# A change to a kernel

A Trainium2 kernel in Tile. Each change is traced through the code before it is run; then its result is given, and at the end why.

## The inputs

From the reference program:

~~~python
D_MODEL = 2048
BATCH = 1
SEQ = 256
DEPTH = 1
CHUNK = 64
Q_BLOCK = 128
ROPE_THETA = 10000.0
NORM_EPS = 1e-6
N_HEADS = 16
N_KV_HEADS = 4
HEAD_DIM = 128
ATTN_WIDTH = N_HEADS * HEAD_DIM
KV_WIDTH = N_KV_HEADS * HEAD_DIM
TOPK_MAX = 256
N_IDX_HEADS = 16
IDX_DIM = 64
SSM_EXPAND = 2
SSM_WIDTH = SSM_EXPAND * D_MODEL
SSM_HEAD_DIM = 64
SSM_HEADS = SSM_WIDTH // SSM_HEAD_DIM
SSM_GROUPS = 8
SSM_STATE = 128
CONV_WIDTH = 4
CONV_CH = SSM_WIDTH + 2 * SSM_GROUPS * SSM_STATE
D_FF = -(-8 * D_MODEL // (3 * 256)) * 256
IN_SIZES = (ATTN_WIDTH, KV_WIDTH, KV_WIDTH, N_IDX_HEADS * IDX_DIM, IDX_DIM, N_IDX_HEADS, SSM_WIDTH, CONV_CH, SSM_HEADS)
IN_COLS = sum(IN_SIZES)
kernel_name = 'hybrid_dsa_ssd_block'
_drawn_inputs = setup_inputs
def setup_inputs(seed: int = 0) -> dict:
    key = jax.random.key(seed)
    ks = jax.random.split(key, 20)
    f32 = jnp.float32
    L = DEPTH
    def nrm(k, shape, fan_in):
        return jax.random.normal(k, shape, f32) * (fan_in ** -0.5)
    def gain(k, shape):
        return 1.0 + 0.02 * jax.random.normal(k, shape, f32)
    dt0 = jnp.exp(jax.random.uniform(ks[8], (L, SSM_HEADS), f32, minval=math.log(1e-3), maxval=math.log(1e-1)))
    return {
        'x': jax.random.normal(ks[0], (BATCH, SEQ, D_MODEL), f32),
        'w_in': nrm(ks[1], (L, D_MODEL, IN_COLS), D_MODEL),
        'w_gate': nrm(ks[2], (L, D_MODEL, 2 * D_MODEL), D_MODEL),
        'w_attn_branch': nrm(ks[3], (L, ATTN_WIDTH, D_MODEL), ATTN_WIDTH),
        'w_ssm_branch': nrm(ks[4], (L, SSM_WIDTH, D_MODEL), SSM_WIDTH),
        'w_out': nrm(ks[5], (L, D_MODEL, D_MODEL), D_MODEL),
        'conv_w': nrm(ks[6], (L, CONV_WIDTH, CONV_CH), CONV_WIDTH),
        'conv_b': 0.02 * jax.random.normal(ks[7], (L, CONV_CH), f32),
        'dt_bias': dt0 + jnp.log(-jnp.expm1(-dt0)),
        'a_log': jnp.log(jax.random.uniform(ks[9], (L, SSM_HEADS), f32, minval=1.0, maxval=16.0)),
        'd_skip': 1.0 + 0.1 * jax.random.normal(ks[10], (L, SSM_HEADS), f32),
        'g_ssm_norm': gain(ks[11], (L, SSM_WIDTH)),
        'g_mix': gain(ks[12], (L, D_MODEL)),
        'g_ffn': gain(ks[13], (L, D_MODEL)),
        'w_ffn_in': nrm(ks[14], (L, D_MODEL, 2 * D_FF), D_MODEL),
        'w_ffn_out': nrm(ks[15], (L, D_FF, D_MODEL), D_FF),
        'g_final': gain(ks[16], (D_MODEL,)),
    }
def setup_inputs(seed=0):
    import zlib
    import numpy as np
    out = dict(_drawn_inputs(seed))
    spreads = {}
    factors = {'conv_b': 3.793, 'g_ssm_norm': 5.338, 'g_ffn': 4.174, 'g_final': 2.904}
    for name, (base, spread) in spreads.items():
        noise = np.random.default_rng([zlib.crc32(name.encode()), seed]).standard_normal(out[name].shape)
        drawn = base * np.exp(spread * noise) if base else spread * noise
        out[name] = __import__('jax').numpy.asarray(drawn.astype(out[name].dtype))
    for name, factor in factors.items():
        out[name] = (out[name] * factor).astype(out[name].dtype)
    return out
~~~

## The kernel

This version passes the check below. Parts that the changes do not touch are left out, as marked.

~~~python
import math
from contextlib import ExitStack, nullcontext
import concourse.bass as bass
import concourse.tile as tile
from concourse import mybir
from concourse._compat import with_exitstack
F32 = mybir.dt.float32
F32R = mybir.dt.float32r
AF = mybir.ActivationFunctionType
ALU = mybir.AluOpType
AX = mybir.AxisListType
P = 128
S = 256
T = S // P
D = 2048
KT = D // P
HD = 128
# ... lines 18 to 23 left out
GROUPS = 8
SH = 64
HPG = SH // GROUPS
# ... lines 27 to 33 left out
QUADS = (1, 1, 1, 0)
C_GM = 0
# ... lines 36 to 41 left out
K_ID = 0
# ... lines 43 to 52 left out
def hybrid_block(ctx, tc, xt, x, consts, cols, heads, gfin, w_a, w_i, w_m, w_g, w_ab, w_sb, w_o, w_f1, w_f2, out):
    nc = tc.nc
    cp = ctx.enter_context(tc.tile_pool(name="cp", bufs=1))
    wraw = ctx.enter_context(tc.tile_pool(name="wraw", bufs=3))
    whi = ctx.enter_context(tc.tile_pool(name="whi", bufs=4))
    wlo = ctx.enter_context(tc.tile_pool(name="wlo", bufs=4))
    big = ctx.enter_context(tc.tile_pool(name="big", bufs=11))
    mid = ctx.enter_context(tc.tile_pool(name="mid", bufs=8))
    ev = ctx.enter_context(tc.tile_pool(name="ev", bufs=2))
    sm = ctx.enter_context(tc.tile_pool(name="sm", bufs=2))
# ... lines 63 to 71 stand in the diff
        uid[0] += 1
        return f"{s}_{uid[0]}"
    def big_t(shape, dt=F32, name="b"):
        return big.tile(shape, dt, tag="s8", name=nm(name))
    def mid_t(shape, dt=F32, name="m"):
        return mid.tile(shape, dt, tag="s4", name=nm(name))
    def ev_t(shape, name):
        return ev.tile(shape, F32, tag="ev", name=nm(name))
    def tr_t(shape, name="tr"):
        return trp.tile(shape, F32, tag="tr", name=nm(name))
    def sd_t(shape, name="sd"):
        return trp.tile(shape, F32, tag="tr", name=nm(name))
# ... lines 84 to 89 left out
    def job_of(steps):
        job = [0, steps]
        jobs.append(job)
        advance(job)
        return job
    def tick(n):
        for job in list(jobs):
            job[0] -= n
            while job[0] <= 0 and job in jobs:
                advance(job)
    def finish(job):
        while job in jobs:
            advance(job)
    PRE = 3000
    hi_ops = []
    xt_sb = [big_t([P, 8, S], name="xt") for _ in range(2)]
# ... lines 106 to 112 left out
    ident = kc[:, K_ID : K_ID + P]
# ... lines 114 to 117 left out
    def ccol(base, i):
        return colp[:, base + i : base + i + 1]
# ... lines 120 to 135 left out
    xtra = []
    turn = [0]
    def hl_tiles():
        turn[0] += 1
        if xtra and turn[0] % 5 == 0:
            return xtra[0].tile([P, 1024], F32R, tag="hi", name=nm("hi")), xtra[0].tile([P, 1024], F32R, tag="lo", name=nm("lo"))
        return whi.tile([P, 1024], F32R, tag="hi", name=nm("hi")), wlo.tile([P, 1024], F32R, tag="lo", name=nm("lo"))
    def gemm(w, first, widths, nk, lhs, before=None, late=0):
        W, two = sum(widths), len(widths) == 2
        per = 1 if two else 2
        cuts = [(sum(widths[:i]), n) for i, n in enumerate(widths)]
        ps = [[], []]
# ... lines 148 to 150 left out
                ps[t] = [mm.tile([P, 512], F32, tag="mm", name=nm("mm"))[:, :n] for n in widths]
# ... lines 152 to 164 left out
                raw = wraw.tile([P, 4, 512], F32, tag="raw", name=nm("raw"))
# ... lines 166 to 204 left out
    def split(dst_hi, dst_lo, src, g=None):
        if g is None:
            nc.scalar.activation(dst_hi, src, AF.Copy)
            nc.vector.tensor_tensor(dst_lo, src, dst_hi.bitcast(F32), ALU.subtract)
        else:
            nc.scalar.activation(dst_hi, src, AF.Copy, scale=g)
            nc.vector.scalar_tensor_tensor(dst_lo, src, g, dst_hi.bitcast(F32), ALU.mult, ALU.subtract)
    def trans_split(src, dst_hi, dst_lo):
        for h in range(2):
            tp = tr_t([P, 2, S])
            for c in range(2):
                for t in range(T):
                    o = (2 * h + c) * P
                    nc.tensor.transpose(tp[:, c, t * P : (t + 1) * P], src(t, o), ident)
# ... lines 219 to 226 stand in the diff
        else:
            ks = (4 * c, 4 * c + 4)
        with tc.high_priority(PRE):
            load_xt(*ks)
# ... lines 231 to 238 stand in the diff
            return hi[i][:, j, t * P : (t + 1) * P], lo[i][:, j, t * P : (t + 1) * P]
        return f
    def lhs_quads(tiles):
        def f(k, t):
# ... lines 243 to 249 stand in the diff
        warm = sd_t([P, 512], name="warm")
        nc.tensor.matmul(warm, wz[:, :P], wz, start=True, stop=True)
    ps_a = gemm(w_a, 0, (400,), KT, lhs_u, u_chunk)[0]
    with tc.issue_after(hi_ops[-1].ins):
# ... lines 254 to 260 left out
    def rs(t):
        return rstd[:, t : t + 1]
    rope = smx.tile([P, 384], F32, tag="rope", bufs=1, name="rope")
    def rope_apply(dst, src, t, nh, half):
        cb, sb = (0, 128) if half == 64 else (256, 320)
        ct = rope[:, cb + t * half : cb + (t + 1) * half].unsqueeze(1)
        st = rope[:, sb + t * half : sb + (t + 1) * half].unsqueeze(1)
        tmp = smx.tile([P, 512], F32, tag="rtmp", name=nm("rtmp"))
        n = nh * 2 * half
        tv = tmp[:, :n].rearrange("p (h two d) -> p h two d", two=2, d=half)
        sv = src.rearrange("p (h two d) -> p h two d", two=2, d=half)
        dv = dst.rearrange("p (h two d) -> p h two d", two=2, d=half)
        sb_ = st.broadcast_to([P, nh, half])
        nc.vector.tensor_tensor(
            dst.rearrange("p (a d) -> p a d", d=half), src.rearrange("p (a d) -> p a d", d=half),
            ct.broadcast_to([P, 2 * nh, half]), ALU.mult,
        )
        nc.vector.tensor_tensor(tv[:, :, 0, :], sv[:, :, 1, :], sb_, ALU.mult)
        nc.vector.tensor_tensor(tv[:, :, 1, :], sv[:, :, 0, :], sb_, ALU.mult)
        nc.vector.tensor_tensor(dv[:, :, 0, :], dv[:, :, 0, :], tv[:, :, 0, :], ALU.subtract)
        nc.vector.tensor_tensor(dv[:, :, 1, :], dv[:, :, 1, :], tv[:, :, 1, :], ALU.add)
    widx = smx.tile([P, T, NIDX], F32, tag="widx", bufs=1, name="widx")
    dcols = cp.tile([P, 5, SH], F32, name="dcols")
# ... lines 284 to 289 left out
    def index_pairs(tok, npair, h0):
        for pr in range(npair):
# ... lines 292 to 301 stand in the diff
                tt = slice(t * P, (t + 1) * P)
# ... lines 303 to 324 stand in the diff
        for t in range(T):
            for i in range(2):
                nc.tensor.matmul(sqp[:, t : t + 1], part[:, i, t * P : (t + 1) * P], onec, start=(i == 0), stop=(i == 1))
        with tc.high_priority(PRE):
# ... lines 329 to 338 left out
        dl, e1, rest = wk0[:SH, 384:640], wk0[:SH, 640:896], wk0[:SH, 896:1024]
        r1, r2, ones, ea = wk1[:SH, 0:256], wk1[:SH, 256:512], wk1[:SH, 512:640], wk1[:SH, 640:641]
# ... lines 341 to 348 left out
        tp = tr_t([P, S])
# ... lines 350 to 353 left out
        nc.scalar.activation(e1, e1, AF.Exp, scale=-1.0)
# ... lines 355 to 363 left out
        nc.vector.tensor_scalar(e1, e1, 2.0, None, ALU.mult)
        nc.vector.scalar_tensor_tensor(r1, dl, 0.0, e1, ALU.max, ALU.add)
        nc.vector.tensor_scalar(r2, r1, ea, -1.0, ALU.mult, ALU.mult)
        nc.vector.memset(ones, 1.0)
# ... lines 368 to 373 stand in the diff
        tp = tr_t([P, S])
        for t in range(T):
            nc.tensor.transpose(tp[:, t * P : (t + 1) * P], kdup[:, t, :], ident)
        nc.vector.tensor_copy(kbd[0:64, 0, :], tp[0:64, :])
        nc.vector.tensor_copy(kbd[64:128, 1, :], tp[64:128, :])
        split(kbd_h, kbd_l, kbd)
        yield 24
# ... lines 381 to 401 stand in the diff
                nc.scalar.activation(a, tp[:, c, :], AF.Identity, scale=ccol(C_CW, 3 * 48 + ch), bias=ccol(C_CB, ch))
                for j in (2, 1, 0):
                    d = 3 - j
                    nc.vector.scalar_tensor_tensor(
# ... lines 406 to 445 stand in the diff
        nc.tensor.matmul(cps[:, 0:S], bT[:, g, 0:P], cT[:, g, :], start=True, stop=True)
        nc.tensor.matmul(cps[:, S:384], bT[:, g, P:S], cT[:, g, P:S], start=True, stop=True)
        cbm = smx.tile([P, 384], F32, tag="cbm", name=nm("cbm"))
        nc.vector.tensor_tensor(cbm[:, 0:P], cps[:, 0:P], tri, ALU.mult)
# ... lines 450 to 460 stand in the diff
            acum_d[g * HPG : (g + 1) * HPG, :].rearrange("h s -> (h s)").partition_broadcast(P),
        )
        yield 6
        cbm = ssm_scores(g)
# ... lines 465 to 471 stand in the diff
            tp = tr_t([P, 512])
            for c in range(4):
                nc.tensor.transpose(tp[:, c * P : (c + 1) * P], xs[:, c, t * P : (t + 1) * P], ident)
            nc.vector.tensor_tensor(
# ... lines 476 to 493 stand in the diff
                    for c in range(2):
                        hh = 2 * m + c
                        h = 4 * q + hh
# ... lines 497 to 500 left out
            for m in range(2):
                k = 2 * q + m
# ... lines 503 to 509 stand in the diff
            tp = tr_t([P, 2, S])
# ... lines 511 to 527 stand in the diff
            nc.tensor.matmul(sqp[:, t : t + 1], part[:, t * P : (t + 1) * P], onec, start=True, stop=True)
        sq = sm.tile([P, T], F32, tag="ssq", name=nm("ssq"))
        nc.vector.tensor_copy(sq, sqp)
        res.extend((rstd_of(sq, 512, "rsg"), yh, yl))
    def ssm_out(g, job, res):
        finish(job)
        r, yh, yl = res
        for nb in range(0, 4, 2):
            ps = gemm(w_sb, 4 * g + nb, (512, 512), 4, lambda k, t: (yh[:, k, t * P : (t + 1) * P], yl[:, k, t * P : (t + 1) * P]))
            for t in range(T):
                for n in range(2):
                    a = acc[t][:, (nb + n) * 512 : (nb + n + 1) * 512]
                    if g == 0:
                        nc.scalar.activation(a, ps[n][t], AF.Copy, scale=r[:, t : t + 1])
                    else:
# ... lines 543 to 551 stand in the diff
    finish(index)
    def heads_T(tok, dst):
        for h in range(2):
            tp = tr_t([P, 2, S])
            for c in range(2):
                for t in range(T):
                    o = (2 * h + c) * P
                    nc.tensor.transpose(tp[:, c, t * P : (t + 1) * P], tok[:, t, o : o + P], ident)
            nc.scalar.activation(dst[:, 2 * h : 2 * h + 2, :], tp, AF.Copy)
# ... lines 561 to 592 stand in the diff
                    nc.tensor.matmul(
                        lg[:, c, :n], qT[:, 2 * hp + c, t * P : (t + 1) * P], kTt[:, j, :n], start=True, stop=True
                    )
                nc.vector.scalar_tensor_tensor(
# ... lines 597 to 602 stand in the diff
            for h in range(4):
                nc.scalar.activation(
                    sc[:, h, :n], sc[:, h, :n], AF.Exp, bias=mx[:, h : h + 1], accum_out=den[:, h : h + 1]
                )
            nc.vector.reciprocal(den, den)
# ... lines 608 to 647 stand in the diff
        m = [big_t([P, 2, 4, S], F32R, name="mT") for _ in range(2)]
        mT.extend(m)
        for t in range(T):
# ... lines 651 to 658 stand in the diff
            yield 12
    for nb in range(0, 4, 2):
        made.append(job_of(merge_steps(nb, gemm(w_ab, 4 * nb, (512, 512), KT, lhs_ya))))
    def quad_steps(q, ops):
        f = big_t([P, 16, P], name="opf")
        for h in range(2):
            tp = tr_t([P, 2, S])
# ... lines 666 to 676 left out
        sub = lambda o, a, b: nc.vector.tensor_tensor(o, a, b, ALU.subtract)
        pairs = f[:, 0:8, :].rearrange("p (k t) n -> p k t n", t=T)
# ... lines 679 to 692 left out
        def get(i):
            if i < 8:
                return a[:, 0, i, :], a[:, 1, i, :]
            if i < 12:
# ... lines 697 to 731 stand in the diff
        return lhs_all(k, t)
    h_sb = [big_t([P, D], name="h") for _ in range(T)]
# ... lines 734 to 736 left out
    def out_steps(nb, ps, xr, behind, wait):
# ... lines 738 to 743 left out
        yield wait
# ... lines 745 to 747 left out
    for nb in range(0, 4, 2):
# ... lines 749 to 752 left out
        ps = gemm(w_o, 4 * nb, (512, 512), KT, lhs_m)
        if nb == 2:
            ahead = fetch(w_f1, 0, QUADS[0])
        quads_made = job_of(out_steps(nb, ps, xr, ahead["last"] if nb == 2 else None, 24 if nb == 2 else 36))
# ... lines 757 to 762 left out
    nc.vector.tensor_copy(rstd2, rstd_of(ssq2, D, "rs0"))
    def op_of(q, i):
# ... lines 765 to 828 stand in the diff
        for h in range(2):
            yield waits[h]
            tp = tr_t([P, 2, S])
# ... lines 832 to 848 left out
        def get(i):
            if i < 8:
                return a[:, 0, i, :], a[:, 1, i, :]
            j = {8: 0, 9: 1, 12: 2}[i]
            for (eh, el), o, n in ext:
                if o <= j < o + n:
                    return eh[:, j - o, :], el[:, j - o, :]
        made.append(get)
    def pair(p, seven, ext, waits):
        ps = block7(w_f1, 8 * p, QUADS, op_of, ahead if p == 0 else None)
        xa, xb = ev_t([P, T, 512], "xa"), ev_t([P, T, 512], "xb")
        x1, x2, x3, x4 = xa[:, 0, :], xa[:, 1, :], xb[:, 0, :], xb[:, 1, :]
        r0, r1 = rstd2[:, 0:1], rstd2[:, 1:2]
        add = lambda o, i, b: nc.vector.tensor_tensor(o, ps[i], b, ALU.add)
# ... lines 863 to 876 left out
        return job_of(act_steps(lambda t, o: (x2, x3)[t][:, o : o + P], seven, ext, waits, made)), made
    def act_of(act, i):
        job, made = act
# ... lines 880 to 904 left out
    first = 0
    for p0, p1, quads in PAIR_GROUPS:
# ... lines 907 to 930 left out
        for nb in (0, 2, 3):
# ... lines 932 to 948 left out
        for nb in range(4):
# ... lines 950 to 955 left out
def _layout(inp):
# ... lines 957 to 959 left out
    def pack(w, cols, k0=0, k1=None):
# ... lines 961 to 966 left out
    wg, wab, wsb, wo = f("w_gate")[0], f("w_attn_branch")[0], f("w_ssm_branch")[0], f("w_out")[0]
# ... lines 968 to 975 left out
    for dim, cb, sb in ((HD, K_CA, K_SA), (IDX, K_CI, K_SI)):
        inv = np.float32(10000.0) ** (-np.arange(0, dim, 2, dtype=np.float32) / np.float32(dim))
        ang = tok[:, None] * inv[None, :].astype(np.float32)
        for base, tab in ((cb, np.cos(ang)), (sb, np.sin(ang))):
            cst[:, base : base + dim] = tab.reshape(T, P, dim // 2).transpose(1, 0, 2).reshape(P, dim)
    qpos = np.arange(P)
    for t, base in ((0, K_V0), (1, K_V1)):
# ... lines 983 to 992 left out
    def pack2(n0, n1):
        b = np.concatenate([n0, n1], axis=1)
        n = b.shape[1]
# ... lines 996 to 1001 stand in the diff
    u_cols = lambda s: w_in[:, s : s + 512]
    pairs = [(u_cols(12368), u_cols(12880)), (u_cols(13392), u_cols(13904))]
# ... lines 1004 to 1021 stand in the diff
        pack7(wf2[512 * p0 : 512 * p1, b : b + 512], wf2[512 * p0 : 512 * p1, b + 512 : b + 1024], quads)
        for p0, p1, quads in PAIR_GROUPS if quads is not None for b in range(0, D, 1024)
    ] + [pack2(*(wf2[512 * PAIR_GROUPS[-1][0] :, s : s + 512] for s in (0, 512)))]
      + [pack(wf2, (s, s + 512), 512 * PAIR_GROUPS[-1][0], DFF) for s in (1024, 1536)])
    return a
def kernel(**inputs):
    import numpy as _np
    import concourse.bacc as _bacc
# ... lines 1030 to 1036 stand in the diff
        args.append(nc.dram_tensor(f"in_{name}_dram", a.shape, _mybir.dt.from_np(a.dtype), kind="ExternalInput").ap())
    args.append(nc.dram_tensor("out_0_dram", (S, D), _mybir.dt.float32, kind="ExternalOutput").ap())
    with _tile.TileContext(nc, schedule_with_timeline_sim=True) as tc:
# ... lines 1040 to 1042 left out
~~~

## The check

Each version is built for the chip and then run in the instruction-level simulator with its race detector on. The run must end, and the outputs must be finite and agree with the reference within bounds. A version can fail by a data race, a semaphore race, a deadlock, NaN or inf, wrong values, a read of memory that it has not written, or a refusal by the build. The simulator fills memory that was never written with NaN and refuses most reads of bytes that still belong to an earlier tile. Tile gives a tile its slot at its first write; tiles of one tag take their slots in the order in which the code first writes them, while other ready work may be reordered; a deadlock over slots is found when the kernel is built.

## Change 1, to the kernel above

~~~diff
--- before.py
+++ after.py
@@ -63,9 +63,9 @@
     smx_ctx = ctx.enter_context(ExitStack())
     smx = smx_ctx.enter_context(tc.tile_pool(name="smx", bufs=2))
     dp = ctx.enter_context(tc.tile_pool(name="dp", bufs=1, space=bass.MemoryType.DRAM))
-    pctx = ctx.enter_context(ExitStack())
-    mm = pctx.enter_context(tc.tile_pool(name="mm", bufs=6, space=bass.MemoryType.PSUM))
-    trp = pctx.enter_context(tc.tile_pool(name="trp", bufs=2, space=bass.MemoryType.PSUM))
+    uop = smx_ctx.enter_context(tc.tile_pool(name="uop", bufs=1))
+    mm = ctx.enter_context(tc.tile_pool(name="mm", bufs=7, space=bass.MemoryType.PSUM, reuse_waits="tile"))
+    trp = ctx.enter_context(tc.tile_pool(name="trp", bufs=1, space=bass.MemoryType.PSUM, reuse_waits="tile"))
     ctx.enter_context(tc.manual_schedule(engines={mybir.EngineType.PE}))
     uid = [0]
     def nm(s):
@@ -219,8 +219,9 @@
             split(dst_hi[:, 2 * h : 2 * h + 2, :], dst_lo[:, 2 * h : 2 * h + 2, :], tp)
             if h == 0:
                 yield 18
-    u_hi = [big_t([P, 8, S], F32R, name="uh") for _ in range(2)]
-    u_lo = [big_t([P, 8, S], F32R, name="ul") for _ in range(2)]
+    ua = [big_t([P, 2, 8, P], F32R, name="ua") for _ in range(4)]
+    def xt_of(k):
+        return xt_sb[k // 8][:, k % 8, :]
     def u_chunk(c, part=0):
         if c == 0:
             ks = (0, 2) if part == 0 else (2, 4)
@@ -231,8 +232,12 @@
             if c == 0 and part == 0:
                 nc.scalar.dma_start(colp[:, C_GM : C_GM + KT], cols[:, C_GM : C_GM + KT])
             for k in range(*ks):
-                i, j = divmod(k, 8)
-                split(u_hi[i][:, j, :], u_lo[i][:, j, :], xt_sb[i][:, j, :], ccol(C_GM, k))
+                q, j = divmod(k, 4)
+                hi, lo = (ua[q][:, i, 2 * j : 2 * j + 2, :].rearrange("p t n -> p (t n)") for i in range(2))
+                split(hi, lo, xt_of(k), ccol(C_GM, k))
+    def lhs_u(k, t):
+        q, j = divmod(k, 4)
+        return ua[q][:, 0, 2 * j + t, :], ua[q][:, 1, 2 * j + t, :]
     def lhs_of(hi, lo):
         def f(k, t):
             i, j = divmod(k, 8)
@@ -243,7 +248,6 @@
             a = tiles[k // 4]
             return a[:, 0, k % 4, t * P : (t + 1) * P], a[:, 1, k % 4, t * P : (t + 1) * P]
         return f
-    lhs_u = lhs_of(u_hi, u_lo)
     wz = cp.tile([P, 512], mybir.dt.bfloat16, name="wz")
     nc.vector.memset(wz, 0.0)
     for i in range(9):
@@ -292,10 +296,10 @@
             tq = tr_t([P, S])
             for t in range(T):
                 nc.tensor.transpose(tq[:, t * P : (t + 1) * P], tok[:, t, pr * P : (pr + 1) * P], ident)
-            qh = smx.tile([P, S], F32R, tag="qih", name=nm("qih"))
-            ql = smx.tile([P, S], F32R, tag="qil", name=nm("qil"))
+            tmp = mid_t([P, 2, S], F32R, name="qtmp")
+            qh, ql = tmp[:, 0, :], tmp[:, 1, :]
             split(qh, ql, tq)
-            yield 12
+            yield 10
             for t in range(T):
                 n = P * (t + 1)
                 dots = sd_t([P, 2, S])
@@ -303,22 +307,24 @@
                 nc.tensor.matmul(dots[:, :, :n], qh[:, tt], kbd_h[:, :, :n], start=True, stop=False)
                 nc.tensor.matmul(dots[:, :, :n], qh[:, tt], kbd_l[:, :, :n], start=False, stop=False)
                 nc.tensor.matmul(dots[:, :, :n], ql[:, tt], kbd_h[:, :, :n], start=False, stop=True)
-                rl = smx.tile([P, 2, S], F32, tag="relu", name=nm("relu"))
+                rl = smx.tile([P, 2, S], F32, tag="rtmp", name=nm("relu"))
                 nc.scalar.activation(rl[:, :, :n], dots[:, :, :n], AF.Relu)
                 for hh in range(2):
                     h = h0 + 2 * pr + hh
                     prev = isc[t] if seen[t] else inits[t]
                     nc.vector.scalar_tensor_tensor(isc[t], rl[:, hh, :n], widx[:, t, h : h + 1], prev, ALU.mult, ALU.add)
                     seen[t] = True
-                yield 12
+                yield 10
     def head_steps():
         xsq = [big_t([P, 8, S], name="xsq") for _ in range(2)]
-        part = smx.tile([P, 2, S], F32, tag="relu", name="part")
+        part = smx.tile([P, 2, S], F32, tag="rtmp", name="part")
         yield 30
         for i in range(2):
             with tc.issue_after(hi_ops[-1].ins):
                 nc.scalar.activation(xsq[i], xt_sb[i], AF.Square)
-            nc.vector.tensor_reduce(part[:, i, :], xsq[i].rearrange("p k s -> p s k"), AX.X, ALU.add)
+            for n in (4, 2):
+                nc.vector.tensor_tensor(xsq[i][:, :n, :], xsq[i][:, :n, :], xsq[i][:, n : 2 * n, :], ALU.add)
+            nc.vector.tensor_tensor(part[:, i, :], xsq[i][:, 0, :], xsq[i][:, 1, :], ALU.add)
             yield 12
         yield 30
         sqp = sd_t([P, T])
@@ -368,6 +374,7 @@
         for t in range(T):
             nc.vector.tensor_tensor_scan(dl[:, t * P : (t + 1) * P], ones, r2[:, t * P : (t + 1) * P], 0.0, ALU.mult, ALU.add)
         nc.vector.tensor_scalar(rest, dl[:, 0:P], -1.0, dl[:, P - 1 : P], ALU.mult, ALU.add)
+        nc.vector.tensor_scalar(r2, dl, -1.0, None, ALU.mult)
         nc.gpsimd.dma_start(acum_d, dl)
         kbd = mid_t([P, 2, S], name="kbd")
         nc.gpsimd.memset(kbd, 0.0)
@@ -381,21 +388,20 @@
         yield from index_pairs(qi_a, 2, 12)
         yield 48
         tp = tr_t([P, 5, SH])
-        for i, src in enumerate((r1[:, 0:P], r1[:, P:S], dl[:, 0:P], dl[:, P:S], rest)):
+        for i, src in enumerate((r1[:, 0:P], r1[:, P:S], r2[:, 0:P], r2[:, P:S], rest)):
             nc.tensor.transpose(tp[:, i, :], src, ident[:SH, :SH])
         nc.vector.tensor_copy(dcols, tp)
-    def conv_take(ps):
-        xk = ev_t([P, T, 512], "xk")
-        for t in range(T):
-            nc.scalar.activation(xk[:, t, :], ps[t], AF.Copy, scale=rs(t))
-        return xk
+    def scaled(v):
+        for t in range(T):
+            nc.scalar.activation(v[t], v[t], AF.Copy, scale=rs(t))
+        return v
     def conv_steps(xk, cb, dst):
         for h in range(2):
             tp = tr_t([P, 2, S])
             for c in range(2):
                 for t in range(T):
                     o = (2 * h + c) * P
-                    nc.tensor.transpose(tp[:, c, t * P : (t + 1) * P], xk[:, t, o : o + P], ident)
+                    nc.tensor.transpose(tp[:, c, t * P : (t + 1) * P], xk[t][:, o : o + P], ident)
             for c in range(2):
                 ch = cb * 4 + 2 * h + c
                 a = dst[:, 2 * h + c, :]
@@ -406,40 +412,183 @@
                         a[:, d:], tp[:, c, : S - d], ccol(C_CW, j * 48 + ch), a[:, d:], ALU.mult, ALU.add
                     )
             if h == 0:
-                yield 12
+                yield 24
         nc.scalar.activation(dst, dst, AF.Silu)
-    def convs(ps, cb, dst):
-        xk = [conv_take(p) for p in ps]
-        yield 18
-        for i in range(2):
-            yield from conv_steps(xk[i], cb + i, dst[:, 4 * i : 4 * i + 4, :])
+    def convs(v, cb, dst):
+        for n in range(2):
+            scaled(v[n])
+        yield 24
+        for n in range(2):
+            yield from conv_steps(v[n], cb + n, dst[:, 4 * n : 4 * n + 4, :])
             yield 24
+    def halves(raw, cuts):
+        out = {}
+        for i, n in cuts:
+            hi, lo = (v[:, : n * 512] for v in hl_tiles())
+            src = raw[:, i : i + n, :].rearrange("p k n -> p (k n)")
+            hi_ops.append(nc.scalar.activation(hi, src, AF.Copy))
+            nc.vector.tensor_tensor(lo, src, hi.bitcast(F32), ALU.subtract)
+            for j in range(n):
+                out[i + j] = hi[:, j * 512 : (j + 1) * 512], lo[:, j * 512 : (j + 1) * 512]
+        return out
+    nts = [0]
+    def fetch(w, i, seven):
+        with tc.high_priority(PRE):
+            raw = wraw.tile([P, 4, 512], F32, tag="raw", name=nm("raw"))
+            nc.sync.dma_start(raw.rearrange("p k n -> p (k n)"), w[i])
+            if not seven:
+                return halves(raw, ((0, 2), (2, 2)))
+            b = halves(raw, ((0, 2),))
+            nts[0] += 1
+            ta = mid_t([P, 2, 512], name="ta")
+            tb = xtra[0].tile([P, 2, 512], F32, tag="tb", name=nm("tb")) if xtra and nts[0] % 2 else mid_t([P, 2, 512], name="tb")
+            nc.vector.tensor_tensor(ta, raw[:, 2:4, :], raw[:, 1:3, :], ALU.subtract)
+            nc.vector.tensor_tensor(tb[:, 0, :], raw[:, 3, :], ta[:, 0, :], ALU.subtract)
+            b["last"] = nc.vector.tensor_tensor(tb[:, 1, :], raw[:, 0, :], tb[:, 0, :], ALU.subtract)
+            for base, t in ((6, tb), (4, ta)):
+                for j, v in halves(t, ((0, 2),)).items():
+                    b[base + j] = v
+            b.update(halves(raw, ((3, 1),)))
+            return b
+    def block7(w, first, quads, get, ahead=None, after=None, order=None):
+        n7 = sum(quads)
+        n1 = 4 * len(quads) - 2 * n7
+        left = {i: 3 * n7 for i in (1, 6, 7)}
+        left.update({i: 3 * (n7 + n1) for i in (2, 3, 4, 5)})
+        if after is not None:
+            left[5], left[8] = 3 * n7, 3 * n1
+        ps = {}
+        def prods(a, *uses):
+            ah, al = a
+            begun = set()
+            for i, b in uses:
+                if i not in ps:
+                    if i == 8:
+                        finish(after)
+                    ps[i] = tr_t([P, 512], "p8") if i == 8 else mm.tile([P, 512], F32, tag="mm", name=nm(f"p{i}"))
+                    begun.add(i)
+            for x, part in ((ah, 0), (ah, 1), (al, 0)):
+                for i, b in uses:
+                    left[i] -= 1
+                    nc.tensor.matmul(ps[i], x, b[part], start=i in begun, stop=left[i] == 0)
+                    begun.discard(i)
+            tick(3 * len(uses))
+        if order is None:
+            order = [(q, part) for q in range(len(quads)) for part in range(2)]
+            if after is not None:
+                order[1:3] = order[2:0:-1]
+        for q, part in order:
+            seven = quads[q] and part == 0
+            if q == part == 0 and ahead is not None:
+                b = ahead
+            else:
+                b = fetch(w, first + 2 * q + part, seven)
+            if seven:
+                prods(get(q, 0), (1, b[1]))
+                prods(get(q, 2), (2, b[0]))
+                prods(get(q, 9), (6, b[6]))
+                prods(get(q, 3), (4, b[7]))
+                prods(get(q, 1), (7, b[5]))
+                prods(get(q, 8), (5, b[4]))
+                prods(get(q, 12), (3, b[3]))
+                continue
+            k0 = 4 if quads[q] else 4 * part
+            d0 = 10 if quads[q] else 8 + 2 * part
+            for k in range(2):
+                a1, a2 = get(q, k0 + 2 * k), get(q, k0 + 2 * k + 1)
+                b0, b1 = b[2 * k], b[2 * k + 1]
+                if after is not None:
+                    prods(a1, (2, b0), (3, b1))
+                    prods(a2, (4, b0), (8, b1))
+                else:
+                    prods(a1, (2, b0))
+                    prods(a2, (4, b0), (5, b1))
+                    prods(get(q, d0 + k), (3, b1))
+        return ps
+    def merged(ps, alloc=ev_t):
+        xa, xb = alloc([P, T, 512], name="xa"), alloc([P, T, 512], name="xb")
+        x1, x2, x3, x4 = xa[:, 0, :], xa[:, 1, :], xb[:, 0, :], xb[:, 1, :]
+        add = lambda o, i, b: nc.vector.tensor_tensor(o, ps[i], b, ALU.add)
+        with tc.high_priority(2 * PRE):
+            nc.scalar.activation(x1, ps[1], AF.Copy)
+            add(x2, 6, x1)
+            add(x3, 7, x2)
+            add(x1, 2, x1)
+            add(x4, 4, x3)
+            add(x2, 5, x2)
+            add(x3, 5, x3)
+            add(x2, 3, x2)
+        return (x1, x4), (x2, x3)
+    us = uop.tile([P, 3, 2, 3, P], F32R, name="us")
+    ud = uop.tile([P, 2, 10, P], F32R, name="ud")
+    swaps = []
+    def operand_steps():
+        yield 60
+        for q in (3, 0, 1, 2):
+            f = big_t([P, 16, P], name="uf")
+            for k in range(4):
+                o = f[:, 2 * k : 2 * k + 2, :].rearrange("p t n -> p (t n)")
+                nc.scalar.activation(o, xt_of(4 * q + k), AF.Copy, scale=ccol(C_GM, 4 * q + k))
+            pairs = f[:, 0:8, :].rearrange("p (k t) n -> p k t n", t=T)
+            sub = lambda o, a, b: nc.vector.tensor_tensor(o, a, b, ALU.subtract)
+            if QUADS[q]:
+                nc.vector.tensor_tensor(f[:, 8, :], f[:, 1, :], f[:, 3, :], ALU.add)
+                sub(f[:, 9, :], f[:, 8, :], f[:, 0, :])
+                sub(f[:, 10, :], f[:, 2, :], f[:, 9, :])
+                sub(f[:, 11:13, :], pairs[:, 2:4, 0, :], pairs[:, 2:4, 1, :])
+                sub(f[:, 13, :], f[:, 0, :], f[:, 1, :])
+                split(us[:, q, 0], us[:, q, 1], f[:, 8:11, :])
+                split(ud[:, 0, 4 + 2 * q : 6 + 2 * q, :], ud[:, 1, 4 + 2 * q : 6 + 2 * q, :], f[:, 11:13, :])
+                swaps.append((ua[q], f[:, 13, :]))
+            else:
+                sub(f[:, 8:12, :], pairs[:, :, 0, :], pairs[:, :, 1, :])
+                split(ud[:, 0, 0:4, :], ud[:, 1, 0:4, :], f[:, 8:12, :])
+            yield 24
+    def op_u(q, i):
+        if i < 8:
+            return ua[q][:, 0, i, :], ua[q][:, 1, i, :]
+        if i in (8, 9, 12) and QUADS[q]:
+            j = {8: 0, 9: 1, 12: 2}[i]
+            return us[:, q, 0, j, :], us[:, q, 1, j, :]
+        j = 2 * q + i - 6 if QUADS[q] else i - 8
+        return ud[:, 0, j, :], ud[:, 1, j, :]
     head = job_of(head_steps())
-    bT = big_t([P, 8, S], name="bT")
-    cT = big_t([P, 8, S], name="cT")
+    operands = job_of(operand_steps())
+    ORDER = ((3, 0), (3, 1), (0, 0), (0, 1), (1, 0), (1, 1), (2, 0), (2, 1))
     mblk = 0
-    def pair_u():
+    def pair_u(w=None):
         nonlocal mblk
-        mblk += 1
-        return gemm(w_m, 8 * (mblk - 1), (512, 512), KT, lhs_u)
-    job_of(convs(pair_u(), 8, bT))
-    job_of(convs(pair_u(), 10, cT))
-    finish(head)
+        if w is None:
+            mblk += 1
+            return block7(w_m, 8 * (mblk - 1), QUADS, op_u, order=ORDER)
+        return block7(w_g, w, QUADS, op_u, order=ORDER)
     def index_steps(ps):
-        qi = [ev_t([P, T, 384], "qi") for _ in range(2)]
+        qi = big_t([P, 2, T, 384], name="qi")
         for b in range(2):
             for t in range(T):
-                rope_apply(qi[b][:, t, :], ps[b][t], t, 6, 32)
+                rope_apply(qi[:, b, t, :], ps[b][t], t, 6, 32)
         yield 36
         for b in range(2):
-            yield from index_pairs(qi[b], 3, 6 * b)
+            yield from index_pairs(qi[:, b], 3, 6 * b)
         for t in range(T):
             for r in range(TOPK // 8):
                 m8 = sm.tile([P, 8], F32, tag="m8", name=nm("m8"))
                 nc.vector.max(m8, isc[t])
                 nc.vector.match_replace(isc[t], m8, isc[t], NEG_SEL)
             nc.vector.tensor_scalar(isc[t], isc[t], -3.2e38, NEG_BIAS, ALU.is_gt, ALU.mult)
-    index = job_of(index_steps(gemm(w_i, 0, (384, 384), KT, lhs_u)))
+    ps_i = gemm(w_i, 0, (384, 384), KT, lhs_u)
+    finish(operands)
+    index = job_of(index_steps(ps_i))
+    for a, f in swaps:
+        split(a[:, 0, 1, :], a[:, 1, 1, :], f)
+    bT = big_t([P, 8, S], name="bT")
+    cT = big_t([P, 8, S], name="cT")
+    v = pair_u()
+    finish(head)
+    conv_b = job_of(convs(merged(v), 8, bT))
+    v = pair_u()
+    finish(conv_b)
+    conv_c = job_of(convs(merged(v), 10, cT))
     acc = [big_t([P, D], name="acc") for _ in range(T)]
     def ssm_scores(g):
         cps = tr_t([P, 384])
@@ -450,11 +599,10 @@
         nc.scalar.activation(cbm[:, P:S], cps[:, P:S], AF.Copy)
         nc.vector.tensor_tensor(cbm[:, S:384], cps[:, S:384], tri, ALU.mult)
         return cbm
-    def ssm_steps(g, psx, psz, res):
-        xk = conv_take(psx)
-        z = ev_t([P, T, 512], "z")
-        for t in range(T):
-            nc.scalar.activation(z[:, t, :], psz[t], AF.Silu, scale=rs(t))
+    def ssm_steps(g, xk, z, res):
+        scaled(xk)
+        for t in range(T):
+            nc.scalar.activation(z[t], z[t], AF.Silu, scale=rs(t))
         abc = big_t([P, HPG, S], name="abc")
         nc.gpsimd.dma_start(
             abc.rearrange("p h s -> p (h s)"),
@@ -465,7 +613,7 @@
         yield 12
         xs = mid_t([P, 4, S], name="xsc")
         yield from conv_steps(xk, g, xs)
-        yield 72
+        yield 40
         xdt = mid_t([P, T, 512], name="xdt")
         hs = slice(g * HPG, (g + 1) * HPG)
         for t in range(T):
@@ -476,18 +624,17 @@
                 xdt[:, t, :].rearrange("p (h d) -> p h d", d=64), tp.rearrange("p (h d) -> p h d", d=64),
                 dcols[:, t, hs].unsqueeze(2).broadcast_to([P, HPG, 64]), ALU.mult,
             )
+            if t == 0:
+                yield 14
         for q in range(2):
             E = big_t([P, 4, 384], name="E")
             for hh in range(4):
                 av = abc[:, 4 * q + hh, :]
-                for lo, ao, i, op in ((0, 0, 2, ALU.subtract), (P, P, 4, ALU.add), (S, P, 3, ALU.subtract)):
-                    h = g * HPG + 4 * q + hh
-                    nc.vector.tensor_scalar(
-                        E[:, hh, lo : lo + P], av[:, ao : ao + P], dcols[:, i, h : h + 1], 0.0, op, ALU.min
-                    )
-            nc.scalar.activation(E, E, AF.Exp)
-            nc.vector.tensor_tensor(E, E, cbm.unsqueeze(1).broadcast_to([P, 4, 384]), ALU.mult)
-            yield 36 - 6 * q
+                h = g * HPG + 4 * q + hh
+                for lo, ao, i in ((0, 0, 2), (P, P, 4), (S, P, 3)):
+                    nc.scalar.activation(E[:, hh, lo : lo + P], av[:, ao : ao + P], AF.Exp, bias=dcols[:, i, h : h + 1])
+            nc.vector.scalar_tensor_tensor(E, E, 1.0, cbm.unsqueeze(1).broadcast_to([P, 4, 384]), ALU.min, ALU.mult)
+            yield 30 - 10 * q
             yp = sd_t([P, 2, S], name="yp")
             for m in range(2):
                 for k, lo, n in ((0, 0, S), (1, S, P)):
@@ -503,7 +650,7 @@
                 nc.vector.scalar_tensor_tensor(
                     xs[:, k, :], xs[:, k, :], ccol(C_DS, 4 * g + k), yp[:, m, :], ALU.mult, ALU.add
                 )
-        yield 30
+        yield 18
         yh = mid_t([P, 4, S], F32R, name="yh")
         yl = mid_t([P, 4, S], F32R, name="yl")
         for h in range(2):
@@ -511,17 +658,18 @@
             for c in range(2):
                 for t in range(T):
                     o = (2 * h + c) * P
-                    nc.tensor.transpose(tp[:, c, t * P : (t + 1) * P], z[:, t, o : o + P], ident)
+                    nc.tensor.transpose(tp[:, c, t * P : (t + 1) * P], z[t][:, o : o + P], ident)
             v = xs[:, 2 * h : 2 * h + 2, :]
             nc.vector.tensor_tensor(v, v, tp, ALU.mult)
             for c in range(2):
                 k = 2 * h + c
                 split(yh[:, k, :], yl[:, k, :], xs[:, k, :], ccol(C_GS, 4 * g + k))
             if h == 0:
-                yield 12
+                yield 16
         nc.scalar.activation(xs, xs, AF.Square)
+        nc.vector.tensor_tensor(xs[:, 0:2, :], xs[:, 0:2, :], xs[:, 2:4, :], ALU.add)
         part = smx.tile([P, 512], F32, tag="rtmp", name=nm("ysq"))[:, :S]
-        nc.vector.tensor_reduce(part, xs.rearrange("p k s -> p s k"), AX.X, ALU.add)
+        nc.vector.tensor_tensor(part, xs[:, 0, :], xs[:, 1, :], ALU.add)
         yield 40
         sqp = sd_t([P, T], name="sqp")
         for t in range(T):
@@ -543,9 +691,10 @@
                         nc.vector.scalar_tensor_tensor(a, ps[n][t], r[:, t : t + 1], a, ALU.mult, ALU.add)
     pend = None
     for g in range(GROUPS):
-        ps = pair_u()
+        v = pair_u()
+        finish(conv_c if pend is None else pend[1])
         res = []
-        job = job_of(ssm_steps(g, *ps, res))
+        job = job_of(ssm_steps(g, *merged(v), res))
         if pend is not None:
             ssm_out(*pend)
         pend = (g, job, res)
@@ -561,32 +710,35 @@
             yield 9
     vh = big_t([P, 2, T, 512], F32R, name="vh")
     kTt = mid_t([P, 4, S], name="kT")
-    def key_steps(psk, psv):
-        kt_ = ev_t([P, T, 512], "ktok")
-        for t in range(T):
-            rope_apply(kt_[:, t, :], psk[t], t, 4, 64)
-            split(vh[:, 0, t, :], vh[:, 1, t, :], psv[t], rs(t))
+    def key_steps(k, v):
+        kt_ = mid_t([P, T, 512], name="ktok")
+        for t in range(T):
+            rope_apply(kt_[:, t, :], k[t], t, 4, 64)
+            split(vh[:, 0, t, :], vh[:, 1, t, :], v[t], rs(t))
         yield 48
         yield from heads_T(kt_, kTt)
-    keys = job_of(key_steps(*pair_u()))
+    v = pair_u()
+    finish(pend[1])
+    keys = job_of(key_steps(*merged(v)))
     ssm_out(*pend)
     finish(keys)
     ya_hi = [big_t([P, 8, S], F32R, name="yah") for _ in range(2)]
     ya_lo = [big_t([P, 8, S], F32R, name="yal") for _ in range(2)]
-    def attn_steps(j, psq, psg):
-        qt = ev_t([P, T, 512], "qtok")
-        sg = ev_t([P, T, 512], "sg")
-        for t in range(T):
-            rope_apply(qt[:, t, :], psq[t], t, 4, 64)
-            nc.scalar.activation(sg[:, t, :], psg[t], AF.Sigmoid, scale=rs(t))
+    def attn_steps(j, q, sg):
+        qt = mid_t([P, T, 512], name="qtok")
+        for t in range(T):
+            rope_apply(qt[:, t, :], q[t], t, 4, 64)
+            nc.scalar.activation(sg[t], sg[t], AF.Sigmoid, scale=rs(t))
             a = acc[t][:, j * 512 : (j + 1) * 512]
-            nc.vector.tensor_tensor(a, a, sg[:, t, :], ALU.mult)
-        yield 36
+            nc.vector.tensor_tensor(a, a, sg[t], ALU.mult)
+        yield 30
         qT = mid_t([P, 4, S], name="qT")
         yield from heads_T(qt, qT)
+        scs = []
         for t in range(T):
             n = P * (t + 1)
             sc = mid_t([P, 4, S], name="sc")
+            scs.append(sc)
             for hp in range(2):
                 lg = sd_t([P, 2, S], name="lg")
                 for c in range(2):
@@ -597,6 +749,7 @@
                     sc[:, 2 * hp : 2 * hp + 2, :n], lg[:, :, :n], HD ** -0.5,
                     isc[t].unsqueeze(1).broadcast_to([P, 2, n]), ALU.mult, ALU.add,
                 )
+                yield 10
             mx = sm.tile([P, 4], F32, tag="mx", name=nm("mx"))
             nc.vector.tensor_reduce(mx, sc[:, :, :n], AX.X, ALU.max, negate=True)
             den = sm.tile([P, 4], F32, tag="den", name=nm("den"))
@@ -608,40 +761,44 @@
             nc.vector.tensor_tensor(
                 sc[:, :, :n], sc[:, :, :n], den.unsqueeze(2).broadcast_to([P, 4, n]), ALU.mult
             )
-            yield 42
-            av = sd_t([P, 4, P], name="av")
-            avf = av.rearrange("p h q -> p (h q)")
+        yield 18
+        for t in range(T):
+            pTs = []
             for s in range(t + 1):
                 tp = tr_t([P, 512])
                 for h in range(4):
-                    nc.tensor.transpose(tp[:, h * P : (h + 1) * P], sc[:, h, s * P : (s + 1) * P], ident)
+                    nc.tensor.transpose(tp[:, h * P : (h + 1) * P], scs[t][:, h, s * P : (s + 1) * P], ident)
                 pT = mid_t([P, 2, 512], F32R, name="pT")
                 split(pT[:, 0, :], pT[:, 1, :], tp)
-                yield 18
-                jd = slice(j * HD, (j + 1) * HD)
+                pTs.append(pT)
+                yield 12
+            av = sd_t([P, 4, P], name="av")
+            avf = av.rearrange("p h q -> p (h q)")
+            jd = slice(j * HD, (j + 1) * HD)
+            for s, pT in enumerate(pTs):
                 nc.tensor.matmul(avf, vh[:, 0, s, jd], pT[:, 0, :], start=(s == 0), stop=False)
                 nc.tensor.matmul(avf, vh[:, 0, s, jd], pT[:, 1, :], start=False, stop=False)
                 nc.tensor.matmul(avf, vh[:, 1, s, jd], pT[:, 0, :], start=False, stop=(s == t))
             i, o = divmod(4 * j, 8)
             split(ya_hi[i][:, o : o + 4, t * P : (t + 1) * P], ya_lo[i][:, o : o + 4, t * P : (t + 1) * P], av)
-            yield 6
+            yield 12
     attn = None
     for j in range(NKV):
-        ps = pair_u()
+        v = pair_u()
         if attn is not None:
             finish(attn)
-        attn = job_of(attn_steps(j, *ps))
+        attn = job_of(attn_steps(j, *merged(v)))
+    sga = []
+    for nb in range(0, 4, 2):
+        v = pair_u(4 * nb)
+        if nb == 2:
+            finish(attn)
+        for v in merged(v, ev_t if nb == 0 else mid_t):
+            for t in range(T):
+                nc.scalar.activation(v[t], v[t], AF.Sigmoid, scale=rs(t))
+            sga.append(v)
     smx_ctx.close()
     xtra.append(ctx.enter_context(tc.tile_pool(name="xtra", bufs=1, reuse_waits="tile")))
-    sga = []
-    for nb in range(0, 4, 2):
-        ps = gemm(w_g, 4 * nb, (512, 512), KT, lhs_u)
-        for n in range(2):
-            sg = mid_t([P, T, 512], name="sga")
-            for t in range(T):
-                nc.scalar.activation(sg[:, t, :], ps[n][t], AF.Sigmoid, scale=rs(t))
-            sga.append(sg)
-    finish(attn)
     lhs_ya = lhs_of(ya_hi, ya_lo)
     mT, made = [], []
     def merge_steps(nb, ps):
@@ -651,8 +808,8 @@
             for n in range(2):
                 sg = sga[nb + n]
                 a = acc[t][:, (nb + n) * 512 : (nb + n + 1) * 512]
-                nc.vector.tensor_tensor(sg[:, t, :], ps[n][t], sg[:, t, :], ALU.mult)
-                nc.vector.tensor_tensor(a, a, sg[:, t, :], ALU.add)
+                nc.vector.tensor_tensor(sg[t], ps[n][t], sg[t], ALU.mult)
+                nc.vector.tensor_tensor(a, a, sg[t], ALU.add)
         yield 36
         for n in range(2):
             yield from trans_split(lambda t, c: acc[t][:, (nb + n) * 512 + c : (nb + n) * 512 + c + P], m[n][:, 0], m[n][:, 1])
@@ -697,35 +854,6 @@
                 return b[:, 0, i - 8, :], b[:, 1, i - 8, :]
             return ext[:, q, 0, :], ext[:, q, 1, :]
         ops.append(get)
-    def halves(raw, cuts):
-        out = {}
-        for i, n in cuts:
-            hi, lo = (v[:, : n * 512] for v in hl_tiles())
-            src = raw[:, i : i + n, :].rearrange("p k n -> p (k n)")
-            nc.scalar.activation(hi, src, AF.Copy)
-            nc.vector.tensor_tensor(lo, src, hi.bitcast(F32), ALU.subtract)
-            for j in range(n):
-                out[i + j] = hi[:, j * 512 : (j + 1) * 512], lo[:, j * 512 : (j + 1) * 512]
-        return out
-    nts = [0]
-    def fetch(w, i, seven):
-        with tc.high_priority(PRE):
-            raw = wraw.tile([P, 4, 512], F32, tag="raw", name=nm("raw"))
-            nc.sync.dma_start(raw.rearrange("p k n -> p (k n)"), w[i])
-            if not seven:
-                return halves(raw, ((0, 2), (2, 2)))
-            b = halves(raw, ((0, 2),))
-            nts[0] += 1
-            ta = mid_t([P, 2, 512], name="ta")
-            tb = mid_t([P, 2, 512], name="tb") if nts[0] % 2 else xtra[0].tile([P, 2, 512], F32, tag="tb", name=nm("tb"))
-            nc.vector.tensor_tensor(ta, raw[:, 2:4, :], raw[:, 1:3, :], ALU.subtract)
-            nc.vector.tensor_tensor(tb[:, 0, :], raw[:, 3, :], ta[:, 0, :], ALU.subtract)
-            b["last"] = nc.vector.tensor_tensor(tb[:, 1, :], raw[:, 0, :], tb[:, 0, :], ALU.subtract)
-            for base, t in ((6, tb), (4, ta)):
-                for j, v in halves(t, ((0, 2),)).items():
-                    b[base + j] = v
-            b.update(halves(raw, ((3, 1),)))
-            return b
     lhs_all = lhs_quads(mT)
     def lhs_m(k, t):
         finish(made[k // 8])
@@ -765,64 +893,7 @@
         if len(ops) <= q:
             finish(quads_made)
         return ops[q](i)
-    pctx.close()
-    mm = ctx.enter_context(tc.tile_pool(name="mmf", bufs=7, space=bass.MemoryType.PSUM, reuse_waits="tile"))
-    trp = ctx.enter_context(tc.tile_pool(name="trf", bufs=1, space=bass.MemoryType.PSUM, reuse_waits="tile"))
     sq5 = sm.tile([P, T, 5], F32, tag="sq5", bufs=1, name="sq5")
-    def block7(w, first, quads, get, ahead=None, after=None):
-        n7 = sum(quads)
-        n1 = 4 * len(quads) - 2 * n7
-        left = {i: 3 * n7 for i in (1, 6, 7)}
-        left.update({i: 3 * (n7 + n1) for i in (2, 3, 4, 5)})
-        if after is not None:
-            left[5], left[8] = 3 * n7, 3 * n1
-        ps = {}
-        def prods(a, *uses):
-            ah, al = a
-            begun = set()
-            for i, b in uses:
-                if i not in ps:
-                    if i == 8:
-                        finish(after)
-                    ps[i] = tr_t([P, 512], "p8") if i == 8 else mm.tile([P, 512], F32, tag="mm", name=nm(f"p{i}"))
-                    begun.add(i)
-            for x, part in ((ah, 0), (ah, 1), (al, 0)):
-                for i, b in uses:
-                    left[i] -= 1
-                    nc.tensor.matmul(ps[i], x, b[part], start=i in begun, stop=left[i] == 0)
-                    begun.discard(i)
-            tick(3 * len(uses))
-        order = [(q, part) for q in range(len(quads)) for part in range(2)]
-        if after is not None:
-            order[1:3] = order[2:0:-1]
-        for q, part in order:
-            seven = quads[q] and part == 0
-            if q == part == 0 and ahead is not None:
-                b = ahead
-            else:
-                b = fetch(w, first + 2 * q + part, seven)
-            if seven:
-                prods(get(q, 0), (1, b[1]))
-                prods(get(q, 2), (2, b[0]))
-                prods(get(q, 9), (6, b[6]))
-                prods(get(q, 3), (4, b[7]))
-                prods(get(q, 1), (7, b[5]))
-                prods(get(q, 8), (5, b[4]))
-                prods(get(q, 12), (3, b[3]))
-                continue
-            k0 = 4 if quads[q] else 4 * part
-            d0 = 10 if quads[q] else 8 + 2 * part
-            for k in range(2):
-                a1, a2 = get(q, k0 + 2 * k), get(q, k0 + 2 * k + 1)
-                b0, b1 = b[2 * k], b[2 * k + 1]
-                if after is not None:
-                    prods(a1, (2, b0), (3, b1))
-                    prods(a2, (4, b0), (8, b1))
-                else:
-                    prods(a1, (2, b0))
-                    prods(a2, (4, b0), (5, b1))
-                    prods(get(q, d0 + k), (3, b1))
-        return ps
     def act_steps(src, seven, ext, waits, made):
         a = big_t([P, 2, 8, P], F32R, name="act")
         f = xtra[0].tile([P, 7, P], F32, tag="f", name=nm("actf")) if seven else None
@@ -996,6 +1067,13 @@
         return b.reshape(-1, 2, 128, n).transpose(0, 2, 1, 3).reshape(-1, 128, 2 * n)
     def blocks(w, k0=0, k1=None):
         return np.concatenate([pack2(w[k0:k1, s : s + 512], w[k0:k1, s + 512 : s + 1024]) for s in range(0, D, 1024)])
+    def pack7(n0, n1, quads):
+        t = []
+        for q, seven in enumerate(quads):
+            r = [(n0[k * 128 : (k + 1) * 128], n1[k * 128 : (k + 1) * 128]) for k in range(4 * q, 4 * q + 4)]
+            t.append(np.concatenate([r[1][0], r[0][0], r[0][1], r[1][1]] if seven else [*r[0], *r[1]], axis=1))
+            t.append(np.concatenate([*r[2], *r[3]], axis=1))
+        return np.stack(t)
     wa = np.concatenate([w_in[:, 3840:4176], w_in[:, 14416:14480]], axis=1)
     a["w_a"] = np.ascontiguousarray(pack(wa, (0, 400)))
     a["w_i"] = pack2(w_in[:, 3072:3456], w_in[:, 3456:3840])
@@ -1004,18 +1082,11 @@
     pairs += [(u_cols(8272 + 512 * g), u_cols(4176 + 512 * g)) for g in range(GROUPS)]
     pairs += [(u_cols(2048), u_cols(2560))]
     pairs += [(u_cols(512 * j), wg[:, 2048 + 512 * j : 2560 + 512 * j]) for j in range(NKV)]
-    a["w_m"] = np.concatenate([pack2(*p) for p in pairs])
-    a["w_g"] = blocks(wg[:, :D])
+    a["w_m"] = np.concatenate([pack7(*p, QUADS) for p in pairs])
+    a["w_g"] = np.concatenate([pack7(wg[:, b : b + 512], wg[:, b + 512 : b + 1024], QUADS) for b in range(0, D, 1024)])
     a["w_ab"] = blocks(wab)
     a["w_sb"] = np.concatenate([blocks(wsb, 512 * g, 512 * (g + 1)) for g in range(GROUPS)])
     a["w_o"] = blocks(wo)
-    def pack7(n0, n1, quads):
-        t = []
-        for q, seven in enumerate(quads):
-            r = [(n0[k * 128 : (k + 1) * 128], n1[k * 128 : (k + 1) * 128]) for k in range(4 * q, 4 * q + 4)]
-            t.append(np.concatenate([r[1][0], r[0][0], r[0][1], r[1][1]] if seven else [*r[0], *r[1]], axis=1))
-            t.append(np.concatenate([*r[2], *r[3]], axis=1))
-        return np.stack(t)
     a["w_f1"] = np.concatenate([
         pack7(wf1[:, 512 * p : 512 * (p + 1)], wf1[:, DFF + 512 * p : DFF + 512 * (p + 1)], QUADS) for p in range(NPAIR)])
     a["w_f2"] = np.concatenate([
@@ -1030,7 +1101,7 @@
     import concourse.tile as _tile
     from concourse import mybir as _mybir
     from concourse.bass_utils import run_bass_kernel_spmd as _run
-    nc = _bacc.Bacc("TRN2", target_bir_lowering=False, num_devices=1)
+    nc = _bacc.Bacc("TRN2", target_bir_lowering=False, num_devices=1, dynamic_dma_scratch_size=4096)
     arrays, args = {}, []
     for name, a in _layout(inputs).items():
         arrays[f"in_{name}_dram"] = a
~~~

### Trace

1. The diff, in order.
 - Pools: `uop` is added, PSUM goes from `mm` 6 + `trp` 2 to 7 + 1, both open to the end.
 - `u_hi/u_lo` become four `ua` tiles (tag s8).
 - `qih/qil` move to tag s4, `relu` and `part` to `rtmp`; `tensor_reduce` becomes pairwise adds.
 - `r2` is rewritten as -dl.
 - `conv_take` gives way to in-place `scaled`; `halves`, `fetch` and `block7` move up; `merged`, `operand_steps` and `op_u` are new.
 - `finish(head)` moves after the first `pair_u`.
 - Decay: the clamp moves behind the exp.
 - Attention: `av` is allocated after all `pT`. Gate tiles come from `merged`.
 - Host packing uses `pack7`; DMA scratch is 4096.

2. PSUM. 7 + 1 = 8 banks, exactly the memory. `block7` opens p1 to p7, all seven `mm` slots. Is another `mm` tile live then? `gemm` holds up to 4, read by `head_steps`, `index_steps`, `ssm_out`, `merge_steps` or `out_steps` in code emitted before the next `block7`; jobs use `trp` only. `merged` reads all seven before the next user. Closed.

3. One `trp` slot: does code hold two at once? `tq` is read by `split` before the yield and `dots` by Relu before `yield 10`. `tp` in `conv_steps` and `xdt`, `lg`, `yp` and `cps` are likewise read before the next tile. The dangerous form was `av` accumulating across `s` while a new `tp` was written; now all `tp` come first, into `pTs`. No cycle in printed code; the consumers in 329-338 and 666-676 are left out.

4. Space. Tag s8 is 8 KiB, s4 is 4 KiB. Freed: `qih` and `qil` 2 × 2 × 1024 = 4096, `relu` 2 × 2048 = 4096, scratch 16384 - 4096 = 12288 if that argument counts bytes per partition (the Trainium skill's SBUF page puts the carveout at 16 KiB): 20480. Added: `us` 3·2·3·128·4 = 9216, `ud` 2·10·128·4 = 10240: 19456. The net is 1024 bytes smaller, so it fits.

5. Big slots, 11. Start: xt 2 + ua 4 + xsq 2 = 8. Head reaches its reductions at ticks 30 and 42, operands starts at 60, so xsq is dead: xt 2 + ua 4 + up to 4 uf = 10. After `finish(operands)` xt is dead: ua 4, three uf held in `swaps`, qi = 8; the swap splits free uf before bT. In the group loop: ua 4, bT, cT, acc 2, abc, E = 10, since `finish` leaves one ssm job alive. Attention: ua 4 + acc 2 + vh 1 + ya 4 = 11, and bT, cT, qi are dead by then. No overflow.

6. Mid slots, 8. Group job: xs, xdt, yh, yl, plus ta, tb, at most 6 in `pair_u`; in `ssm_out` the older yh, yl replace ta, tb, again at most 6. Attention: kTt, sc1, pT0, pT1, ta, tb = 6. In head, wk0/wk1 and kbd allocations are partly left out. `ev`: xa, xb, and each next `merged` follows `finish` of the reader, but for the nb=0 gates, where `attn_steps` has read q and sg before its first yield; the nb=2 gates go to `mid_t`. Holds where printed.

7. Are the seven products right? Let A11=f0, A21=f1, A12=f2, A22=f3. f8=A21+A22, f9=f8-A11, f10=A12-f9, f13=A11-A21. `pack7` order gives raw = B21, B11, B12, B22. ta0=B12-B11, ta1=B22-B12, tb0=B22-ta0, tb1=B21-tb0. So p1=A11·B11, p2=A12·B21, p6=f9·tb0, p4=A22·tb1, p7=f13·ta1, p5=f8·ta0, p3=f10·B22. `merged`: x1=p1+p2, x2=p1+p6+p5+p3, x4=p1+p6+p7+p4, x3=p1+p6+p7+p5: Winograd's four blocks, tb1 carrying the sign. Plain pairs: p5 takes a2·b1, landing in both n1 outputs, and p3 adds (a1-a2)·b1, cancelling for t=0. Right.

8. Flags under `ORDER`. Quad 3 comes first; `begun` sets start on each bank's first use. p2 gets 4 (quad 3) + 3·(1+2) = 13 products; `left` = 3·(3+10) = 39. Each bank holds one group, so the Trainium skill's warning on shared zero regions in PSUM is met. Weight indices: 8 blocks per pair, `8*(mblk-1)`, and 0 and 8 for `w_g`.

9. `op_u`: q=0, i=10,11 gives ud 4,5; q=2 gives 8,9; quad 3, i=8..11 gives 0..3; written by `operand_steps`, finished before. Index 1 must be f13: `split(a[:, 0, 1, :], ...)` is emitted after `gemm(w_i)`, the last plain reader, and before the first `block7`. Tile orders the rewrite after those matmuls.

10. Does `index_steps` run before head wrote rope or kbd_h? Head passes rstd at 30+12+12+30 = 84. `w_i` carries 16·4·3 = 192 matmuls, and jobs advance by ticks during gemm; index pairs wait another 36. The tick lines in gemm are left out, but head is well ahead. Both jobs adding to `isc` is order-free through `seen`. `dcols` is read only after `finish(head)`.

11. Decay. `r2` is rewritten after both scans read it; transposed it is dcols 2 and 3, so bias = -dl replaces the subtract; `rest` keeps index 4. Without the earlier `min 0`, below-diagonal entries give exp(positive). With dt near 0.1 and A near 14, 128 steps reach beyond 88: fp32 infinity. Does it survive? `ALU.min` with 1.0 turns it into 1, then cbm is 0 there through `tri`: product 0, no inf·0. The middle block has both terms ≤ 0. Outputs stay finite; only a check on intermediate tiles would object.

12. Reductions: 8 → 4 → 2 → 1 planes for part, 4 → 2 → 1 for xs, each complete. `part` in `rtmp` is 2048 bytes, the same size, with two slots and short-lived neighbours. `merged` adds take one PSUM input each, legal on VectorE.

13. `smx_ctx.close()` follows `finish(attn)` and the last `pair_u`, so uop and smx have no later reader. `tb` parity: 17 pairs × 3 = 51, then 52 is even, giving `mid_t` as the first f1 fetch had. `turn` still yields one xtra tile in five.

14. Forecast: no certain fault. The riskiest access is the infinite exp in E, closed by the min with 1.0 before the multiply; next is the exact fit of 11 big slots. Passing is the likelier result, with intermediate infinity and left-out slot users as the remaining doubt.

Verdict before the run: it passes the check (chance of passing: 72 in 100).

### Result

The version produced NaN or inf.

~~~text
NonfiniteError: dt.float32@abc_388_2104_set+1536:[[2048, 128], [1, 128]]_acted has 103 nonfinite elements, 0.628662109375%
~~~

## Trying a fix

Step 11 found this. In the message, abc, +1536, row 2048 and 128 columns name `av[:, 0:P]` for head 6 of `abc`, so `q` is 1, `hh` 2 and `i` 2; 103 of 128 × 128 results of that activation, 0.6287 percent, are nonfinite before `ALU.min` acts.

~~~diff
--- before.py
+++ after.py
@@ -633,5 +633,10 @@
                 h = g * HPG + 4 * q + hh
                 for lo, ao, i in ((0, 0, 2), (P, P, 4), (S, P, 3)):
-                    nc.scalar.activation(E[:, hh, lo : lo + P], av[:, ao : ao + P], AF.Exp, bias=dcols[:, i, h : h + 1])
+                    e, b = E[:, hh, lo : lo + P], dcols[:, i, h : h + 1]
+                    if i == 4:
+                        nc.scalar.activation(e, av[:, ao : ao + P], AF.Exp, bias=b)
+                    else:
+                        nc.vector.tensor_scalar(e, av[:, ao : ao + P], b, 0.0, ALU.add, ALU.min)
+                        nc.scalar.activation(e, e, AF.Exp)
             nc.vector.scalar_tensor_tensor(E, E, 1.0, cbm.unsqueeze(1).broadcast_to([P, 4, 384]), ALU.min, ALU.mult)
             yield 30 - 10 * q
~~~

Both diagonal blocks now reach `AF.Exp` at most 0; the middle block adds two nonpositive terms and keeps its bias form. The sign is kept, since `dcols` 2 and 3 hold -dl. No tile or slot is added, only in-place work on `E`, ordered by Tile. The remaining risk is a later fault that the first stop hid, such as the exact fit of 11 big slots or an error in the products. Chance of passing: 88 in 100.

The patched version passed the check.

The run bears out the cause: with the clamp back before `AF.Exp`, the check passes, and none of the later faults that the forecast feared appeared. The patched version was not run on a chip. It is a cure, as the overflow no longer arises. It gives up the bias form in the two diagonal blocks; the middle block keeps it. `ALU.min` with 1.0 stays, now nearly idle.

## Why change 1 failed

The rule that decides: the check rejects infinity in the result of an activation, whatever later instructions make of it. It comes from the message, which names an activation's result. Before the change, `0.0, op, ALU.min` held the exponent at or below 0 ahead of `nc.scalar.activation(E, E, AF.Exp)`.

On a chip the code's arithmetic would likely turn infinity into 1, and `tri` masks it; not run.

The trace in hindsight. Step 11 found the place and then closed it wrongly. It computed "fp32 infinity" and ended "Outputs stay finite; only a check on intermediate tiles would object." The check's failure list names NaN or inf without limiting it to the outputs, and the message names an activation's result, so this infinity was a failure already where it was written. The rescue was tested only for what reaches the output. Step 14 repeated that closing with "closed by the min with 1.0 before the multiply"; its "no certain fault" is false for the same reason, and it kept the infinity only as a doubt beside a forecast of passing.

Step 5 lists one `E` where `for q in range(2)` allocates two; its count of 10 in the group loop rests on the second `E` following the first in its slot, which the step does not say. This did not produce the result, and the patched version passed with the two allocations left as they were.

To carry over. When a clamp moves from before an exponential to after it, bound the exponential's argument with the drawn inputs, masked elements included. Under a check that rejects infinity on the way, a later `min` or zero mask does not excuse it.
